# A change to a kernel

A Trainium2 kernel in raw Bass. Each change is traced through the code before it is run; then its result is given, and at the end why.

## The inputs

From the reference program:

~~~python
D_MODEL = 1024
BATCH = 1
SEQ = 256
DEPTH = 2
HEAD_DIM = 64
MLA_HEADS = 6
MLA_NOPE = 64
MLA_ROPE = 32
MLA_V = 64
MLA_Q_RANK = 256
MLA_KV_RANK = 128
ROPE_THETA = 10000.0
MLA_Q_BLOCK = 128
MOBA_HEADS = 6
MOBA_BLOCK = 256
MOBA_TOPK = 3
MOBA_Q_CHUNK = 32
DIL_PATTERNS = ((128, 1), (512, 4), (2048, 16))
DIL_GROUP_HEADS = 4
DIL_HEADS = DIL_GROUP_HEADS * len(DIL_PATTERNS)
N_ALIBI = DIL_HEADS + MOBA_HEADS
N_BRANCHES = 3
D_FF = 2816
NORM_EPS = 1e-6
NEG_INF = -1e30
MLA_IN = MLA_Q_RANK + MLA_KV_RANK + MLA_ROPE
MOBA_IN = 3 * MOBA_HEADS * HEAD_DIM
DIL_IN = 3 * DIL_HEADS * HEAD_DIM
GATE_IN = N_BRANCHES * D_MODEL
IN_COLS = MLA_IN + MOBA_IN + DIL_IN + GATE_IN
MLA_OUT = MLA_HEADS * MLA_V
MOBA_OUT = MOBA_HEADS * HEAD_DIM
DIL_OUT = DIL_GROUP_HEADS * HEAD_DIM
D_MIX = D_MODEL
FOX_HEADS = D_MIX // (4 * HEAD_DIM)
FOX_WIDTH = FOX_HEADS * HEAD_DIM
CONV_CH = D_MIX // 4
CONV_TAPS = 31
NSA_HEADS = D_MIX // (2 * HEAD_DIM)
NSA_WIDTH = NSA_HEADS * HEAD_DIM
def setup_inputs(seed=0):
    out = dict(first_inputs(seed))
    for name, value in second_inputs(seed + 1).items():
        if name != "x":
            out[name + "_2"] = value
    return out
def setup_inputs(seed=0):
    import zlib
    import numpy as np
    out = dict(_drawn_inputs(seed))
    spreads = {}
    factors = {'ffn1_norm': 7.964,
     'mix_norm': 8.0,
     'q_norm': 8.0,
     'kv_norm': 8.0,
     'ffn2_norm': 8.0,
     'final_norm': 5.236,
     'norm_g_2': 5.225,
     'conv_b_2': 5.202,
     'conv_ln_g_2': 8.0,
     'conv_ln_b_2': 8.0,
     'cmp_pe_k_2': 8.0,
     'cmp_pe_v_2': 3.525,
     'final_g_2': 2.736}
    for name, (base, spread) in spreads.items():
        noise = np.random.default_rng([zlib.crc32(name.encode()), seed]).standard_normal(out[name].shape)
        drawn = base * np.exp(spread * noise) if base else spread * noise
        out[name] = jnp.asarray(drawn.astype(out[name].dtype))
    for name, factor in factors.items():
        out[name] = (out[name] * factor).astype(out[name].dtype)
    return out
~~~

## The kernel

This version passes the check below. Parts that the changes do not touch are left out, as marked.

~~~python
from contextlib import ExitStack
import itertools
import math
import numpy as np
import concourse.bass as bass
from concourse import mybir
F = mybir.dt.float32
FR = mybir.dt.float32r
ALU = mybir.AluOpType
ACT = mybir.ActivationFunctionType
AX = mybir.AxisListType.X
DEPTH = 2
# ... lines 13 to 90 left out
T1_COLS, T2_COLS, T2_GAIN = 18 * 256, 1872, 2560
# ... lines 92 to 94 left out
class Engine:
    def __init__(self, sem):
        self.sem, self.count, self.todo, self.seen = sem, 0, [], {}
    def wait(self, *tokens):
        for tok in tokens:
            if tok is None:
# ... lines 101 to 104 left out
            sem, value = tok
            if self.seen.get(id(sem), 0) < value:
                self.seen[id(sem)] = value
                self.todo.append(lambda e, s=sem, v=value: e.wait_ge(s, v))
    def op(self, emit, *tokens, mark=True):
        self.wait(*tokens)
        if not mark:
            self.todo.append(emit)
            return None
        self.count += 1
        self.todo.append(lambda e: emit(e).then_inc(self.sem, 1))
        return self.sem, self.count
# ... lines 117 to 119 left out
class Ring:
    given = itertools.count(1)
    def __init__(self, items, at=None, free=None, age=None):
        self.items = list(items)
        self.at = list(range(len(self.items))) if at is None else at
        self.free = [None] * len(self.items) if free is None else free
        self.age = [0] * len(self.items) if age is None else age
# ... lines 127 to 132 left out
def weave(side, steps, main, main_steps):
    owed, n = 0.0, main_steps / steps
    for weight in side:
        owed += n * (1 if weight is None else weight)
        while owed >= 1:
            owed -= 1
# ... lines 139 to 147 left out
def pause(n):
    for _ in range(n):
        yield
def until(ready):
    while not ready():
# ... lines 153 to 156 left out
def build(nc, W, gains, qkg, cst, tab1, tab2, x_in, out, widths, tags):
    ctx = ExitStack()
    with ctx:
        made = {}
        def sb(name, shape, dt=F, c=ctx):
            made[name] = made.get(name, -1) + 1
            return c.enter_context(nc.sbuf_tensor(f"{name}_{made[name]}", shape, dt))
        sem = lambda name: ctx.enter_context(nc.semaphore(name))
        x = sb("x", [128, 2, 1024])
        hh = sb("hh", [128, 8, 256], FR)
        hl = sb("hl", [128, 8, 256], FR)
        raw = [sb(f"raw{i}", [128, CH]) for i in range(NRAW)]
        whi = [sb(f"whi{i}", [128, CH], FR) for i in range(NSPLIT)]
        wlo = [sb(f"wlo{i}", [128, CH], FR) for i in range(NSPLIT)]
        kc = sb("kc", [128, K_END])
        tab = sb("tab", [128, T1_COLS])
        wk = sb("wk", [128, 3072])
        half = sb("half", [128, 4])
        stat = sb("stat", [128, 256])
        mean1 = sb("mean1", [128, 128])
        rsb = sb("rsb", [128, 256])
        idr = sb("idr", [128, 128], FR)
        hide = sb("hide", [128, 128], FR)
        banks = [ctx.enter_context(nc.psum_tensor(f"bank{i}", [128, 512], F)) for i in range(8)]
        ident = kc[:, K_ID:K_ID + 128]
        causal = kc[:, K_CAUSAL:K_CAUSAL + 256]
        xn = wk[:, 0:2048].rearrange("p (t n) -> p t n", t=2)
        pe, act, dve, pool, sp = (Engine(sem(n)) for n in ("s_pe", "s_act", "s_dve", "s_pool", "s_sp"))
        s_raw = [sem(f"s_raw{i}") for i in range(NRAW)]
        s_misc = [sem(f"s_misc{i}") for i in range(6)]
        dma_count = {}
        def load(dst, src, s, *tokens):
            sp.wait(*tokens)
            sp.todo.append(lambda e: e.dma_start(dst, src).then_inc(s, 16))
            dma_count[id(s)] = dma_count.get(id(s), 0) + 16
            return s, dma_count[id(s)]
        bank_free, bank_age = [None] * 8, [0] * 8
        MM, SB, TB, OB, WB, M2, O2, EB, S1, TT, XB = (
            Ring(banks, at, bank_free, bank_age)
            for at in ([0, 1, 2], [3, 4], [5, 6], [7], [0, 1, 2, 3, 4, 7], [0, 1], [7, 2], [0, 1, 4, 2, 7],
                       [3], [5], [6]))
        class Stream:
# ... lines 199 to 205 stand in the diff
                    c = self.asked
                    self.asked += 1
                    for f in self.also.pop(c, []):
                        f()
                    i = c % NRAW
                    self.landed[c] = load(raw[i][:, 0:widths[c]], W[c, :, 0:widths[c]], s_raw[i],
                                          self.raw_free.get(c - NRAW))
            def prepare(self, low=None):
                c = self.split
                self.split += 1
                if tags[c] in WHOLE:
                    self.parts[c] = self.landed[c]
                    return
                r, i, w = raw[c % NRAW], c % NSPLIT, widths[c]
                free = self.done_tok.get(c - NSPLIT)
                high = act.op(lambda e: e.activation(whi[i][:, 0:w], r[:, 0:w], ACT.Copy),
                              self.landed[c], free)
                if tags[c] in POOL_LOW and c % 3 == 0:
                    low = pool
                def later():
                    tok = (low or dve).op(lambda e: e.tensor_tensor(wlo[i][:, 0:w], r[:, 0:w],
                                                                    whi[i][:, 0:w].bitcast(F), ALU.subtract),
                                          self.landed[c], high, free)
                    self.parts[c] = [high, tok]
# ... lines 230 to 237 stand in the diff
                    self.prepare(low)
                    self.lows()
                    n -= 1
            def next(self, tag):
                c = self.at
                assert tags[c] == tag, (tags[c], tag, c)
                self.at += 1
                self.lows()
                while self.split < c + NSPLIT and self.split in self.landed and (
# ... lines 247 to 253 stand in the diff
                return c, whi[i], wlo[i], self.parts[c]
            def done(self, c, tok):
                self.done_tok[c] = tok
                if tags[c] in WHOLE:
                    self.raw_free[c] = tok
                    self.fetch()
        st = Stream()
        def mm3(dst, a, b, start, stop, *tokens, mark=False):
            (ah, al), (bh, bl) = a, b
            pe.op(lambda e: e.matmul(dst, ah, bh, start=start, stop=False), *tokens, mark=False)
            pe.op(lambda e: e.matmul(dst, ah, bl, start=False, stop=False), mark=False)
            return pe.op(lambda e: e.matmul(dst, al, bh, start=False, stop=stop), mark=mark)
        def mm(dst, a, b, start, stop, *tokens, mark=False):
            return pe.op(lambda e: e.matmul(dst, a, b, start=start, stop=stop), *tokens, mark=mark)
        def tr(dst, src, *tokens, mark=False):
            n = src.shape[0]
            idn = kc[0:n, K_ID:K_ID + n]
            return pe.op(lambda e: e.transpose(dst, src, idn), *tokens, mark=mark)
        def a_copy(dst, src, *tokens):
            return act.op(lambda e: e.activation(dst, src, ACT.Copy), *tokens)
        def a_scaled(dst, src, rs, *tokens):
            return act.op(lambda e: e.activation(dst, src, ACT.Copy, scale=rs), *tokens)
# ... lines 276 to 281 left out
        def tt(eng, dst, a, b, o, *tokens):
            return eng.op(lambda e: e.tensor_tensor(dst, a, b, o), *tokens)
        def ts(eng, dst, a, s1, s2, o1, o2, *tokens):
            if s2 is None:
# ... lines 286 to 290 left out
        def parts_of(hi, lo, src, *tokens):
            h = a_copy(hi, src, *tokens)
            return h, tt(dve, lo, src, hi.bitcast(F), ALU.subtract, h, *tokens)
        def at_tile(a_ready, t, k):
            if isinstance(a_ready, dict):
                return [a_ready[t, k // 4]] if t is not None else [a_ready[0, k // 4], a_ready[1, k // 4]]
            return a_ready
        def row_group(tag, nk, per, w, a, a_ready, take, hold=1, norm=None, ring=None, fine=False):
# ... lines 299 to 301 left out
            while k < nk:
                held = []
                for _ in range(hold):
                    held.append((k, min(per, nk - k), st.next(tag)))
                    k += per
                for t in range(2):
                    for n_, (k0, n, (c, ch, cl, ready)) in enumerate(held):
# ... lines 309 to 317 left out
                        if t == 1:
                            st.done(c, tok)
                            if len(held) > 1:
                                st.ahead(1)
                    if k >= nk:
                        ring.give(got[t][0], take(t, got[t][1], tok))
                    if t == 0:
                        st.lows()
# ... lines 326 to 329 left out
        def col_tile(tag, dst, nk, a, a_ready, *tokens):
            c, ch, cl, ready = st.next(tag)
            for k in range(nk):
# ... lines 333 to 335 left out
                if k == nk // 2 - 1:
                    st.lows()
                    yield None
            st.done(c, tok)
            yield tok
        def col_pair(tag, a, a_ready, take, ring=None):
            ring = ring or MM
            i, bank, free = ring.take()
            for n in range(2):
                for tok in col_tile(tag, bank[:, n * 256:(n + 1) * 256], 8, a, a_ready, free):
                    if tok is None or n == 0:
# ... lines 347 to 349 left out
        x_tok = [[None, None], [None, None]]
        def out_rows(tag, nk, a, a_ready, scale, after, order=None, ring=None):
# ... lines 352 to 365 left out
            def add(t, tok):
                by, by_tok = scale(t)
                for n in range(2):
                    i, bank, _ = got[2 * t + n]
                    xs = x[:, t, n * 512:(n + 1) * 512]
                    x_tok[t][n] = stt(xs, bank[:, :], by, xs, ALU.mult, ALU.add, tok, by_tok, x_tok[t][n])
                    ring.give(i, x_tok[t][n])
                    after.first(t, n)
            for k in range(nk - held):
                ck = st.next(tag)
                block(0, k, ck)
                st.lows()
                st.done(ck[0], block(1, k, ck))
                yield
            cks = [st.next(tag) for _ in range(held)]
# ... lines 381 to 385 left out
            for n, ck in enumerate(cks):
                tok = block(1, nk - held + n, ck)
                st.done(ck[0], tok)
                if n == 1:
                    after.second(0)
                if n < held - 1:
                    st.ahead(1)
            add(1, tok)
        def mean_square(col, t, src, scratch, *tokens):
            ss = [stat[:, col + i:col + i + 1] for i in range(2)]
            for h in range(2):
                hs = slice(h * 512, (h + 1) * 512)
                a = a_fn(scratch[:, t, hs], src[:, t, hs], ACT.Square, *tokens, accum_out=ss[h])
# ... lines 399 to 403 left out
        class Norm:
            count = 0
            xn_free = [None, None]
            def __init__(self, gains=1):
                self.n, self.gains = Norm.count, gains
                Norm.count += gains
# ... lines 410 to 416 left out
            def first(self, t, h):
                self.row[t][h] = x_tok[t][h]
            def turn(self, t, n):
# ... lines 420 to 423 left out
                if self.gains == 2:
                    g, g_tok = both_gains, both_tok
                else:
                    g, g_tok = kc[:, K_GAIN + self.n * 8:K_GAIN + (self.n + 1) * 8], kc_tok
                each = [(bank[:, k * 128:(k + 1) * 128], g[:, n * 4 + k:n * 4 + k + 1],
                         *(z[:, n * 4 + k, t * 128:(t + 1) * 128] for z in (hh, hl))) for k in range(4)]
                for src, gk, hi, lo in each:
                    high = a_scaled(hi, src, gk, tok, g_tok)
                for src, gk, hi, lo in each:
                    low = stt(lo, src, gk, hi.bitcast(F), ALU.mult, ALU.subtract, high, g_tok)
                TB.give(i, low)
                self.ready[t, n] = low
                self.turned = tok
            def squares(self, t):
                if self.gains == 1:
                    self.spreads(t)
                    return
                if t == 1:
                    self.spreads(0)
                s1 = [stat[:, self.col(t) + 4 + h:self.col(t) + 5 + h] for h in range(2)]
                for h in range(2):
                    hs = slice(h * 512, (h + 1) * 512)
# ... lines 446 to 452 stand in the diff
                if self.gains == 2:
                    self.spreads(1)
            def spreads(self, t):
                Norm.xn_free[t], ss, v = mean_square(self.col(t), t, x, xn, x_tok[t], Norm.xn_free[t])
                if self.gains == 1:
                    r = inverse_root(self.rs(t), ss, v)
                else:
                    s1 = [stat[:, self.col(t) + 4 + h:self.col(t) + 5 + h] for h in range(2)]
                    b = tt(pool, s1[0], s1[0], s1[1], ALU.add, self.first_ms[t])
                    r1 = inverse_root(s1[1], s1[0], b)
                    for _ in range(2):
                        v = tt(pool, ss, ss, s1[1], ALU.mult, v, r1)
                    r = inverse_root(self.rs(t), ss, v)
                    r = tt(pool, self.rs(t), self.rs(t), s1[1], ALU.mult, r, r1)
                    self.kept = self.kept + [(t, s1[1], r1)] if t else [(t, s1[1], r1)]
                b = ts(pool, self.rs_half(t), self.rs(t), 0.5, 1.0, ALU.mult, ALU.mult, r)
                self.rs_tok[t] = b
            def second(self, t):
                for n in range(2):
                    self.turn(t, n)
                self.squares(t)
            def keep(self):
                for t, r1, r1_tok in self.kept:
                    d = v_scaled(x[:, t, :], x[:, t, :], r1, r1_tok, x_tok[t], Norm.xn_free[t])
                    x_tok[t] = [d, d]
# ... lines 478 to 486 left out
        class Last:
            def __init__(self):
                self.n = Norm.count
                Norm.count += 1
            def first(self, t, h):
                n, g = self.n, tab[:, T2_GAIN + 1024:T2_GAIN + 2048]
                col = (2 * n + t) * 6
                hs = slice(h * 512, (h + 1) * 512)
                a_fn(xn[:, t, hs], x[:, t, hs], ACT.Square, x_tok[t][h], Norm.xn_free[t],
# ... lines 496 to 498 left out
                a = act.sem, act.count
# ... lines 500 to 503 left out
                for q in range(2):
                    qs = slice(q * 512, (q + 1) * 512)
                    x_tok[t][q] = stt(x[:, t, qs], x[:, t, qs], rs, g[:, qs], ALU.mult, ALU.mult, b, tab2_tok, a)
                Last.done = load(out[t * 128:(t + 1) * 128, :], x[:, t, :], s_misc[3], x_tok[t])
            def second(self, t):
                return
        def h_last():
            return pe.sem, pe.count
        def ffn(norm, after):
            with ExitStack() as c:
                gh = sb("gh", [128, FF_T, 256], FR, c)
                gl = sb("gl", [128, FF_T, 256], FR, c)
                low_tok = [[] for _ in range(FF_T)]
                rows = wk[:, 2048:3072].rearrange("p (t n) -> p t n", t=2)
                silu, both, turned_tok = [None, None], [None, None], [region[0], region[0]]
                def turn_rows(k0, m):
                    for t in range(2):
# ... lines 521 to 526 left out
                        _, low = parts_of(gh[:, k0:k0 + m, tsl], gl[:, k0:k0 + m, tsl],
                                          bank[:, 0:m * 128].rearrange("p (k n) -> p k n", k=m), tok, region[0])
# ... lines 529 to 552 left out
                region[0] = h_last()
                yield
        region = [None]
# ... lines 556 to 636 left out
        def attend(kind, make_units, width):
            yield from Att([h_last(), (dve.sem, dve.count)], width).run(make_units(kind))
        def mixer1(norm, l, after):
            with ExitStack() as c:
                base = region[0]
                qT = sb("qT", [96, 6, 256], F, c)
                kT = sb("kT", [96, 6, 256], F, c)
                vml = sb("vml", [128, 2, 384], F, c)
                vmo = sb("vmo", [128, 2, 384], F, c)
                vdi = sb("vdi", [128, 2, 768], F, c)
                qk = sb("qk", [128, 18, 256], F, c)
                aT = sb("aT", [128, 2, 384], F, c)
                sts = sb("sts", [128, 160], F, c)
                c2 = ExitStack()
                qtm = sb("qtm", [128, 2, 576], F, c2)
                ktm = sb("ktm", [128, 2, 576], F, c2)
                a1 = sb("a1", [128, 2, 416], F, c2)
                ch_ = sb("ch_", [128, 3, 256], FR, c2)
                cl_ = sb("cl_", [128, 3, 256], FR, c2)
                gq = sb("gq", [128, 384], F, c2)
# ... lines 657 to 779 left out
                bh = sb("bh", [128, 8, 256], FR, c)
                bl = sb("bl", [128, 8, 256], FR, c)
                gates = sb("gates", [128, 2, 3, 1024], F, c)
# ... lines 783 to 814 left out
                def make_units(kind):
                    units = []
                    for t in range(2):
# ... lines 818 to 825 left out
                        for h in range(H_):
# ... lines 827 to 832 left out
                            elif kind == "moba":
                                b0 = 64 * (h % 2)
                                bk = [([(0, nkey, [(qk[b0:b0 + 64, h // 2, tsl],
                                                    qk[b0:b0 + 64, 3 + h // 2, 0:nkey])])],
                                       tab[:, (12 + h) * 256 + lo_:(13 + h) * 256])]
# ... lines 838 to 840 left out
                            else:
# ... lines 842 to 844 left out
                                for gs in sets:
# ... lines 846 to 850 left out
                                    tb_ = tab[:, h * 768:(h + 1) * 768].rearrange("p (g n) -> p g n", g=3)
# ... lines 852 to 878 left out
                def gated(hf, b, t, bank, tok):
                    hs = slice(hf * 512, hf * 512 + 512)
                    g = gates[:, t, b, hs]
                    if b == 0:
                        m_tok[hf, t] = stt(m[:, t, hs], g, 1.0, bank[:, :], ALU.add, ALU.mult, tok, gate_tok[t, 2 * b + hf],
# ... lines 884 to 887 left out
                    m_tok[hf, t] = tt(pool, m[:, t, hs], m[:, t, hs], z, ALU.add, p, m_tok[hf, t])
                    tmp.give(i, m_tok[hf, t])
                    return p
                def turn_merged(hf):
                    lows = []
                    for t in range(2):
# ... lines 894 to 902 left out
                        lows.append(low)
                    merged[hf * 4:hf * 4 + 4] = [dict(enumerate(lows))] * 4
                    return tok
                def branches():
                    got = {}
                    for hf, c4 in BRANCH_BLOCKS:
                        c_, wh, wl, ready = st.next("branch")
                        for j in range(2):
# ... lines 911 to 923 left out
                            if j == 0:
                                st.lows()
                        st.done(c_, tok)
# ... lines 927 to 933 left out
                        next(heads)
                next(both)
                drain(heads)
                yield from both
                out_ = out_rows("out", 8, H, merged, lambda t: (0.5, None), after)
                for _ in range(3):
                    next(out_)
                last = turn_merged(1)
                Norm.xn_free = [last, last]
                yield from out_
                region[0] = h_last()
        def iter_chain(*gens):
            for g in gens:
                yield from g
        def limited(gen, n):
            for _ in range(n):
                if next(gen, "end") == "end":
                    return
                yield
        nm_at = [0]
        nmt = sb("nmt", [128, 128])
        def nm_pair():
# ... lines 956 to 989 stand in the diff
            par = tab[:, T2_PAR + l * PW_COLS:T2_PAR + (l + 1) * PW_COLS]
            tri = tab[:, T2_TRI:T2_TRI + 512].rearrange("p (t n) -> p t n", t=2)
            bd = tab[0:120, T2_BD:T2_BD + 512].rearrange("p (h d) -> p h d", d=64)
            rep = tab[0:15, T2_R:T2_R + 120]
            (ntm, n3, qTh, qTl, kTh, kTl, fqh, fql, fkh, fkl, xT2, hidr, bl32, hid, kcv, kch, kcl, vbd, yp, cv, glu,
             rgn, rgf, rgc, fa, fb, ls, cumh, cuml, oc, oa, ysh, ysl, sm, cw, ntmp, zero) = T.values()
            H = (hh, hl)
            toks = {}
            def pair_parts(high, low, src, *tokens):
                hi = []
                for g in range(2):
                    p = slice(64 * g, 64 * g + 64)
                    hi.append(a_copy(high[p, :, g, :], src[p], *tokens))
                for g in range(2):
                    p = slice(64 * g, 64 * g + 64)
                    lo = tt(dve, low[p, :, g, :], src[p], high[p, :, g, :].bitcast(F), ALU.subtract, hi[g], *tokens)
                return hi[1], lo
            def take_rows(key, dst, w):
                toks[key] = []
                def f(t, bank, tok):
                    if (key, t) == ("nq", 0):
                        norm.late()
# ... lines 1012 to 1015 left out
            def conv_in(n):
                yt = stt(yp[:, n, 30:286], glu[:, n, 1, :], 1.0, glu[:, n, 0, :], ALU.add, ALU.mult, toks["tanh"], base)
                toks["glu_read"] = yt
                w = par[:, PW_TAPS + n * 31:PW_TAPS + (n + 1) * 31]
                return cv[:, n, 0, :], w, par[:, PW_B + n:PW_B + n + 1], yt
            def conv():
                got = [conv_in(n) for n in range(2)]
                s = [None, None]
                for j in range(31):
                    for n, (acc, w, bias, yt) in enumerate(got):
                        y = yp[:, n, j:j + 256]
                        if j == 0:
                            s[n] = ts(dve, acc, y, w[:, 0:1], bias, ALU.mult, ALU.add, yt, zero, base, tab2_tok)
# ... lines 1029 to 1104 left out
            def decay():
# ... lines 1106 to 1117 left out
                d6 = tt(dve, ls[:, :, 0:16].rearrange("p t (n h) -> p t n h", n=4), z4, az4, ALU.subtract, d5, e3,
                        zero, base)
                yield from pause(3)
                i, bank, free = XB.take()
                for t in range(2):
                    tok = mm(bank[:, 0:256], ls[:, t, :], tri[:, t, :], t == 0, t == 1, d6, free, mark=(t == 1))
                cp = parts_of(cumh[:, :], cuml[:, :], bank[:, 0:256], tok, base)
                XB.give(i, cp[1])
                yield
                ch32 = cumh[:, :].bitcast(F)
# ... lines 1128 to 1141 left out
            def turn_n():
                toks["nT"] = {}
                for t in range(2):
                    for n in range(2):
# ... lines 1146 to 1152 left out
                        if n == 0:
                            h = a_fn(qTh[:, :, tsl], src, ACT.Copy, tok, base, scale=-0.125)
                            d = stt(qTl[:, :, tsl], src, -0.125, qTh[:, :, tsl].bitcast(F), ALU.mult, ALU.subtract,
                                    h, tok, base)
                        else:
                            h, d = pair_parts(kTh[:, :, :, tsl], kTl[:, :, :, tsl], src, tok, zero, base)
# ... lines 1159 to 1161 left out
            def tiles():
                def take_fqk(n):
                    def f(bank, tok):
# ... lines 1165 to 1169 left out
                        else:
                            toks["fk"] = list(pair_parts(fkh[:, :, :, :], fkl[:, :, :, :], v, d, zero, base))
# ... lines 1172 to 1174 left out
                for kv in range(2):
                    for q in range(4):
                        c_, wr, _, ready = st.next("cmp")
# ... lines 1178 to 1182 left out
                        st.done(c_, tok)
# ... lines 1184 to 1208 left out
            def conv_out():
                yield from until(lambda: "cgs" in toks)
                for n in range(2):
                    z = ts(dve, cv[:, n, 0, :], cv[:, n, 0, :], par[:, PW_G + n:PW_G + n + 1],
                           par[:, PW_LB + n:PW_LB + n + 1], ALU.mult, ALU.add, toks["ln"])
                e = a_fn(cv[:, :, 1, :], cv[:, :, 0, :], ACT.Tanh, z, scale=0.5)
                yield from pause(2)
                d = stt(cv[:, :, 1, :], cv[:, :, 1, :], 1.0, cv[:, :, 0, :], ALU.add, ALU.mult, e)
                _, ylow = parts_of(ysh[:, :, :], ysl[:, :, :], cv[:, :, 1, :], d, base)
                yield from pause(3)
                yield from until(lambda: len(blocks) <= 2)
                c_, wh, wl, ready = st.next("pw")
# ... lines 1221 to 1227 left out
                st.done(c_, tok)
                tmp = cv[:, :, 0, :]
# ... lines 1230 to 1233 left out
                yield from pause(2)
# ... lines 1235 to 1265 left out
            def nsa_pairs(t, br):
                den, last = 80 + 32 * t + 16 * (br - 1), {}
                g = {"left": 4, "finish": fin_nsa(t, br, den, last), "last": last}
                for h in range(4):
                    nkey, tsl = 128 * (t + 1), slice(t * 128, (t + 1) * 128)
                    qh, ql = (z[:, h, tsl] for z in (qTh, qTl))
                    kh, kl = (z[:, br - 1, :, 0:nkey] for z in (kTh, kTl))
# ... lines 1273 to 1278 left out
            def fox_pairs(t):
                den, last = 144 + 16 * t, {}
                g = {"left": 2, "finish": fin_fox(t, den, last), "last": last}
                for j in range(2):
                    nkey, tsl = 128 * (t + 1), slice(t * 128, (t + 1) * 128)
                    qh, ql = (z[:, j, tsl] for z in (fqh, fql))
                    kh, kl = (z[:, j, :, 0:nkey] for z in (fkh, fkl))
# ... lines 1286 to 1331 left out
                for q in range(2):
                    for k in range(n):
                        tok = mm(bank[:, u["col"][q]:u["col"][q] + 64],
                                 u["pt"][:, (q * n + k) * 128:(q * n + k + 1) * 128], u["v"][q][k], k == 0, k == n - 1,
                                 u["got"], free, u["v_ready"], mark=(q == 1 and k == n - 1))
                pring.give(u["pi"], tok)
                toks["v_read"] = tok
                g["left"] -= 1
                if not g["left"]:
                    O2.give(i, g["finish"](bank, tok))
            kct = []
            def compressed():
                yield from until(lambda: "hid" in toks)
                i, src, tok = toks["hid"]
                c = math.sqrt(2 / math.pi)
                yield
                e = a_fn(hidr[:, :, :], src, ACT.Square, tok, base)
                yield from pause(2)
                d = ts(dve, hidr[:, :, :], hidr[:, :, :], 0.044715 * c, c, ALU.mult, ALU.add, e)
                d = tt(dve, hidr[:, :, :], hidr[:, :, :], src, ALU.mult, d)
                yield from pause(4)
                e = a_fn(hidr[:, :, :], hidr[:, :, :], ACT.Tanh, d)
# ... lines 1354 to 1360 stand in the diff
                        tok = tr(bank[:, (2 * kv + k) * 30:(2 * kv + k + 1) * 30],
# ... lines 1362 to 1368 stand in the diff
                    for g in range(2):
                        for k in range(2):
                            tok = mm(bank[0:15, kv * 128 + g * 64:kv * 128 + (g + 1) * 64],
                                     hid[:, kv, k * 30 + g * 15:k * 30 + (g + 1) * 15], w2[:, k, :],
                                     k == 0, k == 1, hid_tok, free, tab2_tok, mark=(kv == 1 and g == 1 and k == 1))
                d = v_copy(kcv[:, :, :], bank[0:15, 0:256].rearrange("p (a b) -> p a b", a=2), tok, base)
                XB.give(i, d)
                yield from pause(2)
                kc3 = kcv[:, 0, :].rearrange("p (g d) -> p g d", g=2)
                cc = kc[0:15, K_COSC:K_COSC + 8].unsqueeze(1).broadcast_to([15, 2, 8])
                sc = kc[0:15, K_SINC:K_SINC + 8].unsqueeze(1).broadcast_to([15, 2, 8])
                mt = [sm[0:15, 320 + q * 16:320 + (q + 1) * 16].rearrange("p (g d) -> p g d", g=2) for q in range(4)]
                v1, v2 = kc3[:, :, 0:8], kc3[:, :, 8:16]
                r = [tt(pool, mt[0], v1, cc, ALU.mult, d, base), tt(pool, mt[1], v2, sc, ALU.mult, d, base),
                     tt(pool, mt[2], v1, sc, ALU.mult, d, base), tt(pool, mt[3], v2, cc, ALU.mult, d, base)]
                r1 = tt(pool, v1, mt[0], mt[1], ALU.subtract, r)
                r2 = tt(pool, v2, mt[2], mt[3], ALU.add, r, r1)
                yield from pause(5)
                i, bank, free = XB.take()
                tok = tr(bank[:, 0:15], kcv[:, 0, :], r2, free, mark=True)
# ... lines 1389 to 1395 stand in the diff
                    vb = tt(dve, vbd[:, 4 * g:4 * g + 4, :],
                            bank[0:120, g * 64:(g + 1) * 64].unsqueeze(1).broadcast_to([120, 4, 64]),
                            bd[:, 4 * g:4 * g + 4, :], ALU.mult, tok, base)
                XB.give(i, vb)
                yield from pause(3)
                s0 = [cw[:, t, 0:120] for t in range(2)]
                s3 = [z.rearrange("p (h n) -> p h n", n=15) for z in s0]
                d1, d3, e1, d7, d8 = [], [], [], [], []
                for t in range(2):
                    cm = kc[:, K_CM + t * 15:K_CM + (t + 1) * 15].unsqueeze(1).broadcast_to([128, 4, 15])
                    i, bank, free = XB.take()
                    for h in range(4):
                        q2, k2 = ([z[:, h, t * 128:(t + 1) * 128] for z in (qTh, qTl)],
                                  [z[:, :, :].rearrange("p g n -> p (g n)") for z in (kch, kcl)])
                        tok = mm3(bank[:, h * 32:(h + 1) * 32], q2, k2, True, True, kct, free, mark=(h == 3))
                    d1.append([stt(s3[t][:, 4 * g:4 * g + 4, :],
                                   bank[:, 0:128].rearrange("p (h g n) -> p g h n", h=4, g=2)[:, g, :, 0:15],
                                   -1.0, cm, ALU.mult, ALU.add, tok, base) for g in range(2)])
                    XB.give(i, d1[t][1])
                    yield from pause(3)
                for t in range(2):
                    mx = sm[:, 224 + t * 24:224 + t * 24 + 8]
# ... lines 1418 to 1422 left out
                yield from pause(2)
# ... lines 1424 to 1436 left out
                yield from pause(3)
                for t in range(2):
                    yield from until(lambda: t in acc_tok)
                    i, bank, free = XB.take()
                    tok = mm(bank[:, :], cw[0:120, 2 + t, :], vbd[:, :, :].rearrange("p h d -> p (h d)"), True, True,
# ... lines 1442 to 1445 left out
                    yield from pause(3)
            def layer_norm():
                yield from pause(2)
                i, bank, free = O2.take()
                for n in range(2):
                    tok = mm(bank[:, 0:256], mean1[:, :], cv[:, n, 0, :], n == 0, n == 1, toks["conv"], free,
                             mark=(n == 1))
                d = tt(dve, cv[:, :, 0, :], cv[:, :, 0, :], bank[:, 0:256].unsqueeze(1).broadcast_to([128, 2, 256]),
# ... lines 1454 to 1456 left out
                q = a_fn(cv[:, :, 1, :], cv[:, :, 0, :], ACT.Square, d, base)
                yield from pause(3)
                i, bank, free = O2.take()
                for t in range(2):
                    for n in range(2):
                        tok = mm(bank[:, t:t + 1], cv[:, n, 1, t * 128:(t + 1) * 128], mean1[:, 0:1], n == 0, n == 1,
# ... lines 1463 to 1467 left out
                yield from pause(3)
# ... lines 1469 to 1472 left out
                e = tt(dve, cv[:, :, 0, :], cv[:, :, 0, :], bank[:, 0:256].unsqueeze(1).broadcast_to([128, 2, 256]),
# ... lines 1474 to 1479 left out
            def nsa_out(t):
                yield from until(lambda: parts_in[t] == 3 and parts_in[1] >= 2 and ("ng", t) in toks)
                yield from pause(2 - 2 * t)
# ... lines 1483 to 1485 left out
                yield from pause(2)
# ... lines 1487 to 1495 left out
            def fox_out():
                lows = []
# ... lines 1498 to 1502 left out
                yield from pause(2)
# ... lines 1504 to 1510 left out
                yield from pause(2)
# ... lines 1512 to 1524 left out
                next(decays)
                next(first)
                next(main)
                next(taps)
            drain(first)
            free_w = [h_last(), (dve.sem, dve.count)]
            sring = Ring([wk[:, z * 512:(z + 1) * 512] for z in range(3)], free=[free_w] * 3)
            pring = Ring([wk[:, z * 512:(z + 1) * 512] for z in range(3, 6)], free=[free_w] * 3)
            sides = [iter_chain(decays, fox_out()), iter_chain(taps, layer_norm(), conv_out()),
                     compressed(), nsa_out(0)]
            finale = nsa_out(1)
            ending = out_rows("out", 8, lhs, mixed, lambda t: (1.0, None), after, OUT2, EB)
            owed, main_left = [0.0], [True]
            def tick():
                owed[0] += 22 / 54
                while owed[0] >= 1 and main_left[0]:
                    owed[0] -= 1
                    main_left[0] = next(main, "end") != "end"
                for z in sides:
                    next(z, None)
                if not main_left[0] and owed[0] >= 1.2 and blocks and mixed[OUT2[4 - len(blocks)]]:
                    owed[0] = 0.0
# ... lines 1547 to 1552 stand in the diff
            for i in range(n + 3):
                late[0] = not main_left[0]
                if i < n:
                    at_pair.append(next(todo))
                    scores(at_pair[i])
                    tick()
                if 0 <= i - 2 < n:
                    turn(at_pair[i - 2])
                tick()
                if 0 <= i - 3 < n:
# ... lines 1563 to 1568 stand in the diff
            while blocks:
                for z in sides:
                    next(z, None)
                if mixed[OUT2[4 - len(blocks)]]:
                    blocks.pop()
                    next(ending)
            for z in sides:
                drain(z)
            mixed[4:8] = [nsa_low] * 4
            next(ending)
            drain(finale)
            yield from ending
            region[0] = h_last()
        half_tok = pool.op(lambda e: e.memset(half[:, :], -0.5))
        mean_tok = pool.op(lambda e: e.memset(mean1[:, :], 1.0 / 256))
        kc_tok = load(kc[:, :], cst, s_misc[3])
        x_tok = [[load(x[:, 0, :], x_in[0:128, :], s_misc[4])] * 2, None]
        st.fetch(2)
        x_tok[1] = [load(x[:, 1, :], x_in[128:256, :], s_misc[2])] * 2
        st.fetch()
        pool.wait(half_tok, mean_tok)
        pe.wait(kc_tok, mean_tok)
# ... lines 1591 to 1596 left out
        for n in range(2):
            cur.turn(0, n)
            st.prepare()
            st.lows()
        cur.squares(0)
        idr_tok = [a_copy(idr[:, :], ident, kc_tok),
                   ts(dve, hide[:, :], causal[:, 128:256], -1.0, None, ALU.mult, None, kc_tok)]
        tab2_tok, tab_at = None, [None]
        for l in range(DEPTH):
            nxt = Norm()
            if l == 0:
                for n in range(6):
                    ts_ = slice(n * T1_COLS // 6, (n + 1) * T1_COLS // 6)
                    def piece(ts_=ts_):
                        tab_at[0] = load(tab[:, ts_], tab1[:, ts_], s_misc[5])
                    st.also[20 + 7 * n] = [piece]
            run_phase(ffn(cur, nxt))
            tab_tok = tab_at[0]
            if l == 0:
                dve.wait(kc_tok)
                act.wait(kc_tok)
            cur, nxt = nxt, Norm()
            run_phase(mixer1(cur, l, nxt))
# ... lines 1620 to 1625 stand in the diff
                        tab_at[0] = load(tab[:, ts_], tab2[:, ts_], s_misc[5], done)
                    st.also[st.asked + 16 + 7 * n] = [piece]
                for n in range(2):
                    def piece(n=n):
                        tab_at[0] = load(tab[:, T2_GAIN + n * 1024:T2_GAIN + (n + 1) * 1024], gains[n], s_misc[5], done)
                    st.also[st.asked + 37 + 7 * n] = [piece]
# ... lines 1632 to 1638 stand in the diff
            cur = nxt
        sp.wait(Last.done)
        assert st.at == len(widths)
        block = ctx.enter_context(nc.Block())
        @block.sync
        def _(e):
            sp.run(e)
        @block.gpsimd
        def _(e):
            pool.run(e)
        @block.scalar
        def _(e):
            act.run(e)
        @block.vector
        def _(e):
            dve.run(e)
        @block.tensor
        def _(e):
            pe.run(e)
def run_phase(gen):
    drain(gen)
def constants():
# ... lines 1661 to 1674 left out
    for (c, s), tab in (((K_COS, K_SIN), rot(10000.0, 32, pos)), ((K_COS2, K_SIN2), rot(500000.0, 16, pos))):
        for at, a in zip((c, s), tab):
# ... lines 1677 to 1709 left out
def params(inp, l):
    p = np.zeros((128, PW_COLS), np.float32)
    p[:, PW_TAPS:PW_TAPS + 62] = inp["conv_w_2"][l].reshape(31, 2, 128).transpose(2, 1, 0).reshape(128, 62)
    for at, name in ((PW_B, "conv_b_2"), (PW_G, "conv_ln_g_2"), (PW_LB, "conv_ln_b_2")):
        p[:, at:at + 2] = inp[name][l].reshape(2, 128).T
    for at, name in ((PW_PEK, "cmp_pe_k_2"), (PW_PEV, "cmp_pe_v_2")):
        p[:, at:at + 16] = inp[name][l].reshape(16, 128).T
# ... lines 1717 to 1720 left out
def kernel(**inputs):
# ... lines 1722 to 1736 left out
    for n, (name, l) in enumerate(GAINS):
        kc[:, K_GAIN + n * 8:K_GAIN + (n + 1) * 8] = (inp[name] if l is None else inp[name][l]).reshape(8, 128).T
# ... lines 1739 to 1745 left out
    aps = {k: nc.dram_tensor(k, v.shape, F, kind="ExternalInput").ap() for k, v in arrays.items()}
    out = nc.dram_tensor("out", (256, 1024), F, kind="ExternalOutput").ap()
# ... lines 1748 to 1750 left out
~~~

## The check

Each version is built for the chip and then run in the instruction-level simulator with its race detector on. The run must end, and the outputs must be finite and agree with the reference within bounds. A version can fail by a data race, a semaphore race, a deadlock, NaN or inf, wrong values, a read of memory that it has not written, or a refusal by the build. The simulator fills memory that was never written with NaN and refuses most reads of bytes that still belong to an earlier tile.

## Change 1, to the kernel above

~~~diff
--- before.py
+++ after.py
@@ -199,7 +199,7 @@
             def __init__(self):
                 self.at = self.split = self.asked = 0
                 self.landed, self.parts, self.done_tok, self.raw_free = {}, {}, {}, {}
-                self.owed, self.also = [], {}
+                self.owed, self.also, self.kept = [], {}, 0
             def fetch(self, first=NRAW):
                 while self.asked < min(len(widths), first) or (
                         self.asked < len(widths) and self.asked - NRAW in self.raw_free):
@@ -230,8 +230,8 @@
                     self.raw_free[c] = [high, tok]
                     self.fetch()
                 self.owed.append(later)
-            def lows(self):
-                while self.owed:
+            def lows(self, kept=None):
+                while len(self.owed) > (self.kept if kept is None else kept):
                     self.owed.pop(0)()
             def ahead(self, n, low=None):
                 while n and self.split in self.landed and self.split - NSPLIT in self.done_tok:
@@ -247,7 +247,7 @@
                         self.split < NSPLIT or self.split - NSPLIT in self.done_tok):
                     self.prepare()
                 if c not in self.parts:
-                    self.lows()
+                    self.lows(0)
                 if tag in WHOLE:
                     return c, raw[c % NRAW], None, self.parts[c]
                 i = c % NSPLIT
@@ -446,7 +446,7 @@
                     a1 = a_fn(xn[:, t, hs], x[:, t, hs], ACT.Square, x_tok[t][h], Norm.xn_free[t], accum_out=s1[h])
                 for h in range(2):
                     hs = slice(h * 512, (h + 1) * 512)
-                    x_tok[t][h] = tt(pool, x[:, t, hs], x[:, t, hs], tab[:, T2_GAIN + h * 512:T2_GAIN + (h + 1) * 512],
+                    x_tok[t][h] = tt(dve if t else pool, x[:, t, hs], x[:, t, hs], tab[:, T2_GAIN + h * 512:T2_GAIN + (h + 1) * 512],
                                      ALU.mult, a1, self.turned, tab_at[0])
                 self.first_ms[t] = a1
             def late(self):
@@ -956,34 +956,48 @@
             i = nm_at[0] % 64
             nm_at[0] += 1
             return nmt[:, 2 * i:2 * i + 2]
-        def mixer2_tiles():
-            base = region[0]
+        def zeroed_tiles(base):
+            Z = {
+                "kTh": sb("kTh", [128, 2, 2, 256], FR),
+                "kTl": sb("kTl", [128, 2, 2, 256], FR),
+                "fkh": sb("fkh", [128, 2, 2, 256], FR),
+                "fkl": sb("fkl", [128, 2, 2, 256], FR),
+                "kch": sb("kch", [128, 2, 16], FR),
+                "kcl": sb("kcl", [128, 2, 16], FR),
+                "yp": sb("yp", [128, 2, 286]),
+                "ls": sb("ls", [128, 2, 128]),
+            }
+            Z["zero"] = []
+            def clear():
+                Z["zero"] += [pool.op(lambda e, z=z: e.memset(z, 0.0), base)
+                              for z in (Z["kTh"][:, :, :, :].bitcast(F), Z["kTl"][:, :, :, :].bitcast(F),
+                                        Z["kch"][:, :, :].bitcast(F), Z["kcl"][:, :, :].bitcast(F), Z["ls"][:, :, :],
+                                        Z["fkh"][:, :, :, :].bitcast(F), Z["fkl"][:, :, :, :].bitcast(F),
+                                        Z["yp"][:, :, 0:30])]
+            return Z, clear
+        def mixer2_tiles(Z):
             new = lambda name, shape, dt=F: sb(name, shape, dt)
             T = {
                 "ntm": new("ntm", [128, 2, 1024]), "n3": new("n3", [128, 2, 284]),
                 "qTh": new("qTh", [128, 4, 256], FR), "qTl": new("qTl", [128, 4, 256], FR),
-                "kTh": new("kTh", [128, 2, 2, 256], FR), "kTl": new("kTl", [128, 2, 2, 256], FR),
+                "kTh": Z["kTh"], "kTl": Z["kTl"],
                 "fqh": new("fqh", [128, 2, 256], FR), "fql": new("fql", [128, 2, 256], FR),
-                "fkh": new("fkh", [128, 2, 2, 256], FR), "fkl": new("fkl", [128, 2, 2, 256], FR),
+                "fkh": Z["fkh"], "fkl": Z["fkl"],
                 "xT2": new("xT2", [128, 2, 2, 128]), "hidr": new("hidr", [30, 2, 256]),
                 "bl32": new("bl32", [128, 2, 480]), "hid": new("hid", [128, 2, 60]),
-                "kcv": new("kcv", [15, 2, 128]), "kch": new("kch", [128, 2, 16], FR),
-                "kcl": new("kcl", [128, 2, 16], FR), "vbd": new("vbd", [120, 8, 64]),
-                "yp": new("yp", [128, 2, 286]), "cv": new("cv", [128, 2, 2, 256]),
+                "kcv": new("kcv", [15, 2, 128]), "kch": Z["kch"],
+                "kcl": Z["kcl"], "vbd": new("vbd", [120, 8, 64]),
+                "yp": Z["yp"], "cv": new("cv", [128, 2, 2, 256]),
                 "glu": new("glu", [128, 2, 2, 256]), "rgn": new("rgn", [128, 2, 512]),
                 "rgf": new("rgf", [128, 2, 256]), "rgc": new("rgc", [128, 2, 256]),
                 "fa": new("fa", [128, 2, 256], FR), "fb": new("fb", [128, 2, 2, 256], FR),
-                "ls": new("ls", [128, 2, 128]), "cumh": new("cumh", [128, 256], FR),
+                "ls": Z["ls"], "cumh": new("cumh", [128, 256], FR),
                 "cuml": new("cuml", [128, 256]), "oc": new("oc", [128, 2, 512]),
                 "oa": new("oa", [128, 2, 256]), "ysh": new("ysh", [128, 2, 256], FR),
                 "ysl": new("ysl", [128, 2, 256], FR), "sm": new("sm", [128, 400]),
                 "cw": new("cw", [128, 4, 128]), "ntmp": tab[:, 2048:2560],
             }
-            T["zero"] = [pool.op(lambda e, z=z: e.memset(z, 0.0), base)
-                         for z in (T["kTh"][:, :, :, :].bitcast(F), T["kTl"][:, :, :, :].bitcast(F),
-                                   T["kch"][:, :, :].bitcast(F), T["kcl"][:, :, :].bitcast(F), T["ls"][:, :, :],
-                                   T["fkh"][:, :, :, :].bitcast(F), T["fkl"][:, :, :, :].bitcast(F),
-                                   T["yp"][:, :, 0:30])]
+            T["zero"] = Z["zero"]
             return T
         def mixer2(norm, l, after, T):
             base = region[0]
@@ -1354,7 +1368,7 @@
                 yield from pause(3)
                 toks["gelu"] = stt(hidr[:, :, :], hidr[:, :, :], 1.0, src, ALU.add, ALU.mult, e)
                 M2.give(i, toks["gelu"])
-                yield from pause(4)
+                yield from pause(5)
                 i, bank, free = XB.take()
                 for kv in range(2):
                     for k in range(2):
@@ -1362,7 +1376,7 @@
                                  hidr[:, kv, k * 128:(k + 1) * 128], toks["gelu"], free, mark=(kv == 1 and k == 1))
                 hid_tok = v_scaled(hid[:, :, :], bank[:, 0:120].rearrange("p (a b) -> p a b", a=2), 0.5, tok, base)
                 XB.give(i, hid_tok)
-                yield from pause(3)
+                yield from pause(4)
                 i, bank, free = XB.take()
                 for kv in range(2):
                     w2 = par[:, (PW_W2K, PW_W2V)[kv]:(PW_W2K, PW_W2V)[kv] + 128].rearrange("p (k d) -> p k d", k=2)
@@ -1389,7 +1403,7 @@
                 kct.extend(pair_parts(kch[:, :, 0:15].unsqueeze(1), kcl[:, :, 0:15].unsqueeze(1),
                                       bank[:, 0:15].unsqueeze(1), tok, zero, base))
                 XB.give(i, kct[1])
-                yield from pause(3)
+                yield from pause(5)
                 i, bank, free = XB.take()
                 tok = mm(bank[0:120, 0:128], rep, kcv[:, 1, :], True, True, d, free, mark=True)
                 for g in range(2):
@@ -1547,6 +1561,7 @@
                     blocks.pop()
                     next(ending)
             blocks = [0] * 4
+            st.kept = 1
             todo = iter_chain(nsa_pairs(0, 1), nsa_pairs(0, 2), nsa_pairs(1, 1), fox_pairs(0), fox_pairs(1),
                               nsa_pairs(1, 2))
             n, at_pair = 20, []
@@ -1563,6 +1578,7 @@
                     values(at_pair[i - 3])
                 tick()
                 yield
+            st.kept = 0
             Norm.xn_free = [toks["v_read"]] * 2
             next(finale)
             drain(main)
@@ -1620,6 +1636,8 @@
             cur, nxt = nxt, Norm(gains=1 + (l == DEPTH - 1))
             if l == DEPTH - 1:
                 done = dve.sem, dve.count
+                Z, clear = zeroed_tiles([region[0], done, (act.sem, act.count)])
+                st.also[st.asked + 30] = [clear]
                 for n in range(3):
                     ts_ = slice(n * T2_COLS // 3, (n + 1) * T2_COLS // 3)
                     def piece(ts_=ts_):
@@ -1632,7 +1650,7 @@
             run_phase(ffn(cur, nxt))
             tab2_tok = tab_at[0]
             cur = nxt
-        tiles2 = mixer2_tiles()
+        tiles2 = mixer2_tiles(Z)
         for l in range(DEPTH):
             nxt = Last() if l == DEPTH - 1 else Norm()
             run_phase(mixer2(cur, l, nxt, tiles2))
~~~

### Trace

1. The diff, hunk by hunk.
 - `Stream.__init__`: adds `self.kept = 0`.
 - `lows(kept=None)`: leaves `self.kept` entries in `self.owed`; this delays `wlo` writes and `raw_free`.
 - `next`: uses `self.lows(0)` when chunk c has no parts.
 - `squares`: the gain product on `x` moves to `dve` for t=1; operands are `x` and `tab`.
 - `zeroed_tiles(base)` is new: eight SBUF tiles and a `clear` closure holding seven pool memsets plus one for `yp`'s first 30 columns, filling `Z["zero"]`. `mixer2_tiles(Z)` takes those tiles over.
 - `compressed`: three pauses get longer (4 to 5, 3 to 4, 3 to 5); no buffer changes.
 - `mixer2`: `st.kept = 1` before the pair loop, `st.kept = 0` after it.
 - The driver at `l == DEPTH - 1`: `Z, clear = zeroed_tiles(...)`, with `st.also[st.asked + 30] = [clear]`.
 - `mixer2_tiles(Z)` at the call.

2. `lows` with kept = 1. Take `owed = [later(40)]`: `len > 1` is false, so it stays. After `prepare` of 41 the list has two entries and `later(40)` runs. Can a consumer meet a chunk with no low part? `next` tests `if c not in self.parts: self.lows(0)`, which empties the list, and `later` sets `self.parts[c] = [high, tok]`. For a WHOLE tag `prepare` sets `self.parts[c] = self.landed[c]` directly. The lag closes for values.

3. Can the lag starve the loads? `fetch` needs `self.asked - NRAW in self.raw_free`, which `later` sets for split chunks. Chunk c - NRAW was consumed by `next` before c is asked for, and that `next` had its `later` run. Every token is made by an operation already appended to some engine's list, so no wait refers to something later in the same list. Deferral moves the dve subtraction later but still ahead of the matmul that waits for it. The first trip has an empty list, a middle trip leaves one owed, and after the loop `st.kept = 0` lets the next `lows` clear it. No deadlock is seen here.

4. `squares` on dve for t=1. Does the multiply overwrite `x` while another engine reads it? Its tokens are `a1, self.turned, tab_at[0]`. `a1` is the second ACT Square; the Trainium skill describes ScalarE's queue as strict FIFO, and `a1` is a completion count of the later of two ops, so the first one is counted too. `self.turned` is the PE transpose token of the last `turn(1, 1)`. `tab_at[0]` is the DMA token. The earlier writes of `x` are covered through `a1`, which waited on `x_tok[t][h]`. Both inputs are SBUF tiles starting at partition 0, legal for `tensor_tensor` on VectorE. Then `spreads(1)` takes `x_tok[t]`, the new dve tokens. This closes.

5. Space for Z during the last `ffn`. Z is 4 x 4096 + 2 x 128 + 2288 + 1024 = 19952 bytes per partition. `gh` and `gl` are 22 x 256 x 4 = 22528 bytes each, 45056 together, if `FF_T` is 2816/128. The sum is 65008. The whole tile set of `mixer2` totals about 92.6 KB and already fitted on the same base. Z goes on `ctx` after `mixer1`'s stack has closed, and `ffn`'s own stack is opened and closed above it. Space closes.

6. Does `T.values()` still unpack in the right order? The keys remain in the old places: `kTh`, `kTl`, `fqh`, `fql`, `fkh`, `fkl`, ..., `kch`, `kcl`, `vbd`, `yp`, ..., `ls`, ..., `ntmp`, and `T["zero"]` is added last. The names match, and the list object `Z["zero"]` is shared, so a late `clear` would still be seen.

7. Would the memsets, run early, collide with `mixer1`'s last accesses? The base is `[region[0], done, (act.sem, act.count)]`, formed after `mixer1` is emitted: PE's last mark, DVE's count and ACT's count. Pool's own earlier ops precede the memsets in the same queue, and their results were consumed by the engines named. No race is apparent, provided `clear` is called.

8. Is `clear` called? The only caller is `fetch`: `for f in self.also.pop(c, []): f()`. The entry is written as `st.also[st.asked + 30] = [clear]`. The next lines are `for n in range(3):` with `st.also[st.asked + 16 + 7 * n] = [piece]`. No call between them advances `st.asked`: `piece` is only defined, not run. By hand with `st.asked = A`:
 - n = 0: key A + 16.
 - n = 1: key A + 23.
 - n = 2: key A + 16 + 14 = A + 30.
 The last trip assigns a fresh list to key A + 30, an assignment rather than an append. `[clear]` is replaced by `[piece]` for the third slice of `tab2`. The gain pieces go to A + 37 and A + 44 and do not collide. So `clear` has no remaining reference in `st.also` and is never called.

9. Does anything else fill the zeros? The old block `T["zero"] = [pool.op(... memset ...)]` is removed from `mixer2_tiles`, and `T["zero"] = Z["zero"]` hands over an empty list. Waiting on it adds no wait, so no hang follows; the memsets are simply absent. Are the zeroed bytes written elsewhere?
 - `ls`: `decay` writes `ls[:, :, 0:16]`, while the matmul takes `ls[:, t, :]`, all 128 columns. The printed code shows no writer for columns 16 to 127.
 - `yp`: `conv_in` writes `yp[:, n, 30:286]`; `conv` at j = 0 reads `yp[:, n, 0:256]`, so columns 0 to 29 are unwritten.
 - `kTh`, `kTl`, `fkh`, `fkl`: `pair_parts` writes `high[p, :, g, :]` with p = 0:64 for g = 0 and 64:128 for g = 1. The other half of each g stays unwritten, and `kh, kl = (z[:, br - 1, :, 0:nkey] ...)` reads all 128 partitions.
 - `kch`, `kcl`: column 15 and the off-diagonal halves are unwritten, yet `mm3` reads all of `kch`.
 The bytes under Z last held `mixer1`'s tiles or were never written. The check refuses most reads of bytes belonging to an earlier tile, and fills never-written memory with NaN.

10. Which reader comes first? `conv` at j = 0 runs early in `mixer2` for l = 0, before the pair loop that reads the K tiles. It reads bytes not written under the new name.

11. The longer pauses in `compressed` only move emission: each bank is still taken from `XB` with its `free` token, and `hid_tok`, `kct` and `d` remain as tokens. They close.

12. Weighing. The overwritten `also` entry is certain on every schedule: key A + 30 is assigned twice and the second assignment wins. Its effect is a read of unwritten or stale bytes in `yp`, `ls` or the K tiles. A NaN or a wrong value downstream is possible if stale bytes were readable, but the refusal of the read is met first. The forecast is failure by reading memory never written under its tile.

Verdict before the run: it reads memory that it has not written, or goes out of bounds (chance of passing: 3 in 100).

### Result

The version read memory that it had not written, or went out of bounds.

~~~text
RuntimeError: Attempt to read data for sbuf tensor yp_0 (id: 79) accessed memory that's potentially conflicting with
  - vmo_1 (line 163, 
~~~

## Trying a fix

Step 8 found this fault: the third `tab2` slice takes `clear`'s key. The cut message names `yp_0` over bytes of `mixer1`'s `vmo_1`, as step 9's unwritten columns 0 to 29 predict. `clear` needs an unused key; 31 lies between 30 and 37.

~~~diff
--- before.py
+++ after.py
@@ -1638,5 +1638,5 @@
                 done = dve.sem, dve.count
                 Z, clear = zeroed_tiles([region[0], done, (act.sem, act.count)])
-                st.also[st.asked + 30] = [clear]
+                st.also[st.asked + 31] = [clear]
                 for n in range(3):
                     ts_ = slice(n * T2_COLS // 3, (n + 1) * T2_COLS // 3)
~~~

The five pieces keep offsets 16, 23, 30, 37 and 44, so offset 31 is reached between them and `clear` fills the shared `Z["zero"]` before `mixer2` waits on it. No space is added. The new risk is that the memsets now run during `ffn`, guarded only by the PE, ACT and DVE counts in `base`; the `kept` lag is also first exercised here. Both trace as ordered, so a pass is likely. Chance of passing: 88 in 100.

The patched version passed the check.

The run confirms that the `clear` call at offset 31 fills the zeros in time in the simulator; the patched version was not run on a chip. The patch cures the fault and gives up no part of the change. The lag of `kept`, `squares` on `dve` and the longer pauses passed only together, so none is proven alone. The printed driver shows no other key assigned twice.

## Why change 1 failed

A plain assignment to a dictionary key replaces the entry there, and `fetch` can call only what is left; the code shows this. The check supplies the rule that, for most reads, bytes must be written under their new tile before the read. Before the change `mixer2_tiles` emitted the memsets itself, so no key could lose them.

By the code a chip would be harmed too (not run): without the zeros, the convolution's left padding and the unwritten halves of the key tiles hold old data, which enters the sums.

The trace in hindsight. Step 8 decided it, and the message confirms step 9's `yp` entry; it says nothing of `ls` and the key tiles. Step 3 is false in "Chunk c - NRAW was consumed by `next` before c is asked for": for split chunks `later` sets `raw_free` and calls `fetch`, which can come before that chunk's `next`. Its conclusion survives without that claim. Step 5 takes `FF_T` as 22 from a left-out line, and step 7's claim that the named engines consumed the results of Pool's earlier ops is a guess. Step 3's empty list on the first trip rests on left-out lines. The patched version, which keeps all the other edits and does run `clear`, settles the doubts on `lows`, dve in `squares`, space and pauses together, and for the simulator only.

To carry over. When a change registers deferred work under computed keys by plain assignment, list every key the neighbouring loops assign, last trip included. A lost entry here removed both the memsets and the tokens meant to guard them.
